# A change to a kernel

A Trainium2 kernel in raw Bass. Each change is traced through the code before it is run; then its result is given, and at the end why.

## The inputs

From the reference program:

~~~python
D_MODEL = 2048
BATCH = 1
SEQ = 256
DEPTH = 2
N_A = DEPTH // 2
N_B = DEPTH - N_A
MEM_LEN = 256
RET_HEADS = 8
RET_DK = D_MODEL // 16
RET_DV = 2 * RET_DK
RET_CHUNK = 128
RET_THETA_BASE = 10000.0
DIL_CONFIG = ((128, 1), (512, 4), (2048, 16))
DIL_HEADS = 16
DIL_DH = D_MODEL // 16
DIL_BLOCK = 128
MEM_HEADS = 4
MEM_DH = D_MODEL // 8
EPS = 1e-6
RET_QK_W = RET_HEADS * RET_DK
RET_V_W = RET_HEADS * RET_DV
DIL_W = DIL_HEADS * DIL_DH
MEM_W = MEM_HEADS * MEM_DH
MIX_W_A = RET_V_W + MEM_W
MIX_W_B = DIL_W + MEM_W
IN_W_A = 2 * RET_QK_W + 2 * RET_V_W + 2 * MEM_W
IN_W_B = len(DIL_CONFIG) * DIL_W + DIL_W + 2 * MEM_W
KV_W = 2 * len(DIL_CONFIG) * DIL_W
GRID_W = 64
CTX_LEN = 256
N_MIXERS = 4
ROPE_BASE = 10000.0
NEG_INF = -1e30
BLOCK = 128
HEAD_DIM = 128
SWA_HEADS = D_MODEL // HEAD_DIM
SWA_KV_HEADS = SWA_HEADS // 4
SWA_WINDOW = BLOCK
SWA_WIDTH = SWA_HEADS * HEAD_DIM
SWA_IN = SWA_WIDTH + 2 * SWA_KV_HEADS * HEAD_DIM + SWA_WIDTH
MLA_Q_RANK = 512
def setup_inputs(seed=0):
    out = dict(first_inputs(seed))
    for name, value in second_inputs(seed + 1).items():
        if name != "x":
            out[name + "_2"] = value
    return out
def setup_inputs(seed=0):
    import zlib
    import numpy as np
    out = dict(_drawn_inputs(seed))
    spreads = {}
    factors = {'norm_a': 3.068,
     'norm_b': 8.0,
     'mem_norm_g': 8.0,
     'kv_norm_g': 8.0,
     'final_norm_g': 2.904,
     'ctx_2': 3.542,
     'norm_g_2': 8.0,
     'ada_b_2': 7.628,
     'swa_q_g_2': 8.0,
     'swa_k_g_2': 8.0,
     'swa_sink_2': 8.0,
     'mla_qa_g_2': 8.0,
     'mla_kva_g_2': 8.0,
     'mla_w_qb_2': 3.466,
     'mla_qn_nope_g_2': 8.0,
     'mla_qn_pe_g_2': 8.0,
     'mla_kn_nope_g_2': 8.0,
     'mla_kn_pe_g_2': 8.0}
    for name, (base, spread) in spreads.items():
        noise = np.random.default_rng([zlib.crc32(name.encode()), seed]).standard_normal(out[name].shape)
        drawn = base * np.exp(spread * noise) if base else spread * noise
        out[name] = __import__('jax').numpy.asarray(drawn.astype(out[name].dtype))
    for name, factor in factors.items():
        out[name] = (out[name] * factor).astype(out[name].dtype)
    return out
~~~

## The kernel

This version passes the check below. Parts that the changes do not touch are left out, as marked.

~~~python
import math
from contextlib import ExitStack
import numpy as np
import concourse.bass as bass
from concourse import mybir
F32 = mybir.dt.float32
F32R = mybir.dt.float32r
I32 = mybir.dt.int32
ALU = mybir.AluOpType
ACT = mybir.ActivationFunctionType
AX = mybir.AxisListType
P = 128
D = 2048
KD = D // P
SEQ = 256
TT = SEQ // P
NB = 512
EPS = 1e-6
RING = 4
CK = 2
KSTEP = CK * P
RET_HEADS, RET_DK, RET_DV = 8, 128, 256
MEM_HEADS, MEM_DH = 4, 256
MEM_W = MEM_HEADS * MEM_DH
# ... lines 25 to 28 left out
MIX_W = D + MEM_W
# ... lines 30 to 72 left out
def at(index, add=0, div=1, mul=1):
# ... lines 74 to 78 left out
def later(index, n, reg=None, stride=0):
# ... lines 80 to 84 left out
        self.halves, self.width = halves, width
# ... lines 86 to 107 left out
def build(nc, a, out):
    ctx = ExitStack()
    with ctx:
# ... lines 111 to 113 left out
        def sem(name):
            if name not in sems:
                sems[name] = ctx.enter_context(nc.semaphore(name))
            return sems[name]
# ... lines 118 to 122 left out
        proj = sb("proj", [P, 20 * NB])
# ... lines 124 to 128 left out
        small = sb("small", [P, 112])
        magic = sb("magic", [P, 16], I32)
        work = sb("work", [P, 5120])
# ... lines 132 to 137 left out
        psum = ctx.enter_context(nc.psum_tensor("psum", [P, 8, NB], F32))
        flat = psum[:, :, :].rearrange("p b n -> p (b n)")
        mix_dram = nc.dram_tensor("mix_dram", (2, SEQ, MIX_W), F32, kind="Internal").ap()
        ada_dram = nc.dram_tensor("ada_dram", (2, 2, 3 * D), F32, kind="Internal").ap()
# ... lines 142 to 228 left out
        def load_chunk(sp, p, ch, b, k, c):
            slot = ch[0] % RING
            col = p.column(b, 0 if c is None else c)
            if ch[0] >= RING:
                sp.wait_ge(lo_ready, at(ch, 1 - RING))
                if not k and not isinstance(col, int):
                    sp.sem_inc(paced, 1)
            src = p.weight[k * KSTEP:(k + 1) * KSTEP, bass.ds(col, p.width)]
            sp.dma_start(raw[:, slot, :, 0:p.width], src.rearrange("(u p) n -> p u n", p=P)).then_inc(raw_in[slot], 16)
# ... lines 238 to 269 left out
        def fill_load(sp, name, c=None):
# ... lines 271 to 282 left out
            if used[1]:
                sp.sem_inc(paced, 1)
        def fill_multiply(pe, name, c=None):
            for n in range(ABLK):
# ... lines 287 to 289 left out
                for k in range(ACH):
                    pe.wait_ge(raw_in[k % RING], at((split_at[0] + used[0] + RING + k,
                                                     split_at[1] + used[1]), RING, RING, 16))
                    for u in range(CK):
                        last = nc.tensor.matmul(psum[0:2, 2 * pair, :], condT[:, k * CK + u, :],
                                                raw[:, k % RING, u, :], start=(k == 0 and u == 0),
                                                stop=(k == ACH - 1 and u == CK - 1))
                    last.then_inc(ada_used, 1)
        def fill_take(act, name, c=None):
            for n in range(ABLK):
# ... lines 300 to 307 left out
                act.dma_start(ada_dram[layer, :, bass.ds(block * NB, NB)], astage[:, :]).then_inc(ada_stored, 16)
# ... lines 309 to 335 left out
        def multiply(pe, name, operands, c=None, prep=None):
            p = prods[name]
            if prep is not None:
                ph, src, tiles = prep
# ... lines 340 to 342 left out
            for b, ch, g, _ in p.loop(pe, turn_of(p, c), prep is not None):
                for k in range(p.chunks):
                    slot = (ch[0] + k) % RING
                    if prep is not None and isinstance(b, int) and b == 0:
                        if k:
                            prep_pe(pe, ph, src, range(min(4 + rate * (k - 1), groups), min(4 + rate * k, groups)))
                        pe.wait_ge(tiles_split, before[ph] + per_chunk * (k + 1))
                    pe.wait_ge(lo_ready, at(ch, k + 1))
                    for half in range(p.halves):
# ... lines 352 to 354 left out
                        for t in range(TT):
                            for u in range(CK):
                                passes = operands(k * CK + u, half, t)
                                for n, (left, right) in enumerate(passes):
                                    last = nc.tensor.matmul(
# ... lines 360 to 362 left out
                        if k == p.chunks - 1 and half < p.halves - 1:
                            last.then_inc(first_half_done, 1)
                    last.then_inc(split_free, 1)
# ... lines 366 to 370 left out
        def take_copy(dst, halves=1, func=ACT.Copy):
            def take(b, ch, g, h, p):
                for half in range(halves):
# ... lines 374 to 376 left out
                    parts, tiles, width = to.shape[0], to.shape[1], to.shape[2]
# ... lines 378 to 401 left out
        def rsqrt(x, n):
            dve, y, h, t = nc.vector, small[:, 64:64 + n], small[:, 80:80 + n], small[:, 96:96 + n]
            x = x[:, 0:n]
            dve.tensor_scalar(x, x, EPS, None, ALU.add)
            dve.drain()
            dve.tensor_scalar(y.bitcast(I32), x.bitcast(I32), 1, None, ALU.logical_shift_right)
            dve.tensor_scalar(h, x, 0.5, None, ALU.mult)
            dve.drain()
            dve.tensor_tensor(y.bitcast(I32), magic[:, 0:n], y.bitcast(I32), ALU.subtract)
            dve.drain()
            steps = 3
            for n in range(steps):
                dve.tensor_tensor(t, y, y, ALU.mult)
                dve.drain()
                dve.tensor_tensor(t, t, h, ALU.mult)
                dve.drain()
                dve.scalar_tensor_tensor(out=y, in0=t, scalar=1.5, in1=y, op0=ALU.subtract, op1=ALU.mult)
                dve.drain()
            dve.tensor_scalar(x, y, (-1.0) ** steps, None, ALU.mult)
            dve.drain()
        def row_scale(src, scr, tiles, width):
            dve = nc.vector
            for t in range(tiles):
                dve.tensor_tensor_reduce(scr(t), src(t), src(t), 1.0 / width, 0.0, ALU.mult, ALU.add,
                                         small[:, t:t + 1])
            dve.drain()
            rsqrt(small[:, 0:tiles], tiles)
# ... lines 429 to 463 left out
        def rotate(lo, hi, cos, sin, shape, scr):
# ... lines 465 to 470 left out
            for to, x, w in ((t[0], lo, cos), (t[1], hi, sin), (t[2], lo, sin), (t[3], hi, cos)):
                dve.tensor_tensor(to, x, w, ALU.mult)
            dve.drain()
            dve.tensor_tensor(lo, t[0], t[1], ALU.subtract)
            dve.tensor_tensor(hi, t[2], t[3], ALU.add)
            dve.drain()
        rows_ready, tiles_turned = sem("rows_ready"), sem("tiles_turned")
        tiles_hi, tiles_split = sem("tiles_hi"), sem("tiles_split")
        preps = (("memn0", KD), ("xn0", KD), ("mixa", MIX_W // P), ("memn1", KD), ("xn1", KD), ("kvn", KD),
                 ("mixb", MIX_W // P), ("swa", 2 * KD), ("mixs", 2 * KD), ("mla", 2 * KD), ("cqn", 4), ("ckvn0", 2), ("ckvn1", 2), ("mixm", KD))
# ... lines 481 to 487 stand in the diff
            for g in groups:
                if g == 0:
                    pe.wait_ge(rows_ready, rows_of(ph))
                if before[ph] + g >= 4:
                    pe.wait_ge(tiles_split, before[ph] + g - 3)
                for kk in range(2):
                    for t in range(TT):
                        cols = slice(kk * SEQ + t * P, kk * SEQ + (t + 1) * P)
                        last = nc.tensor.transpose(psum[:, 4 + (before[ph] + g) % 4, cols], src(t, 2 * g + kk),
                                                   ident[:, :])
                last.then_inc(tiles_turned, 1)
# ... lines 499 to 501 left out
        def prep_act(act, ph, kt, hi, gain, shift=None):
            for g in range(kt // 2):
                act.wait_ge(tiles_turned, before[ph] + g + 1)
                for kk in range(2):
                    k = 2 * g + kk
                    tile = psum[:, 4 + (before[ph] + g) % 4, kk * SEQ:(kk + 1) * SEQ]
                    scale = 1.0 if gain is None else gain(k)
# ... lines 509 to 511 left out
                    last = nc.scalar.activation(hi(k), tile, ACT.Identity, scale=scale, bias=bias)
                last.then_inc(tiles_hi, 1)
        def prep_dve(dve, ph, kt, hi, lo, gain, shift=None):
            for g in range(kt // 2):
                dve.wait_ge(tiles_hi, before[ph] + g + 1)
                for kk in range(2):
                    k = 2 * g + kk
                    tile = psum[:, 4 + (before[ph] + g) % 4, kk * SEQ:(kk + 1) * SEQ]
                    if shift is not None:
                        last = dve.tensor_tensor(lo(k), shifted_scr(ph, g, kk), hi(k).bitcast(F32), ALU.subtract)
                    elif gain is not None:
                        last = dve.scalar_tensor_tensor(out=lo(k), in0=tile, scalar=gain(k),
                                                        in1=hi(k).bitcast(F32), op0=ALU.mult, op1=ALU.subtract)
                    else:
                        last = dve.tensor_tensor(lo(k), tile, hi(k).bitcast(F32), ALU.subtract)
# ... lines 527 to 539 stand in the diff
                if n >= 4:
                    pe.wait_ge(sem(f"{ph}_tcopied"), at(index, n - 3))
                col = 0
                for src in sources:
                    d = src.shape[1]
                    last = nc.tensor.transpose(psum[0:d, bank, col:col + P], src, ident[:, :])
                    col += P
                last.then_inc(sem(f"{ph}_tturned"), 1)
        def turn_act(act, ph, groups, index=(0, [])):
            for n, (sources, dst) in enumerate(groups):
                act.wait_ge(sem(f"{ph}_tturned"), at(index, n + 1))
                d = sources[0].shape[1]
                nc.scalar.activation(dst, psum[0:d, 4 + n % 4, 0:len(sources) * P], ACT.Copy)\
                    .then_inc(sem(f"{ph}_tcopied"), 1)
        def att_pe(pe, ph, units, probs, probsT, index=(0, [])):
            def scores(n):
                for left, right, col, start, stop in units[n]["qk"]:
                    width = right.shape[1]
                    base = 2 * NB * (n % 2) + col
                    last = nc.tensor.matmul(flat[:, base:base + width], left, right, start=start, stop=stop)
                last.then_inc(sem(f"{ph}_scores"), 1)
            scores(0)
            scores(1)
            for n, unit in enumerate(units):
                keys = len(unit["v"])
                pe.wait_ge(sem(f"{ph}_probs"), at(index, n + 1))
                for j in range(keys):
                    last = nc.tensor.transpose(flat[:, 4 * NB + j * P:4 * NB + (j + 1) * P],
                                               probs[n % 2][:, j * P:(j + 1) * P], ident[:, :])
                last.then_inc(sem(f"{ph}_probsT"), 1)
                if n + 2 < len(units):
                    scores(n + 2)
                pe.wait_ge(sem(f"{ph}_pcopied"), at(index, n + 1))
                if n >= 2:
                    pe.wait_ge(sem(f"{ph}_taken"), at(index, n - 1))
                for j, v in enumerate(unit["v"]):
                    last = nc.tensor.matmul(psum[:, 6 + n % 2, 0:v.shape[1]], probsT[:, j * P:(j + 1) * P], v,
                                            start=(j == 0), stop=(j == keys - 1))
                last.then_inc(sem(f"{ph}_output"), 1)
            pe.wait_ge(sem(f"{ph}_taken"), at(index, len(units)))
        def att_act(act, ph, units, probs, probsT, masked, index=(0, [])):
            def exps(n):
                unit = units[n]
                width = len(unit["v"]) * P
                act.wait_ge(sem(f"{ph}_bias"), at(index, n + 1))
                bias = small[:, 34 + n % 2:35 + n % 2]
                src = flat[:, 2 * NB * (n % 2):2 * NB * (n % 2) + width] if unit["mask"] is None \
                    else masked[n % 2][:, 0:width]
                last = nc.scalar.activation(probs[n % 2][:, 0:width], src, ACT.Exp, bias=bias, scale=unit["scale"],
                                            accum_out=small[:, 36 + n % 4:37 + n % 4])
                if unit["sink"] is not None:
                    last = nc.scalar.activation(small[:, 56 + n % 4:57 + n % 4], unit["sink"], ACT.Exp, bias=bias)
                last.then_inc(sem(f"{ph}_probs"), 1)
            exps(0)
            for n, unit in enumerate(units):
                if n + 1 < len(units):
                    exps(n + 1)
                width = len(unit["v"]) * P
                act.wait_ge(sem(f"{ph}_probsT"), at(index, n + 1))
                nc.scalar.activation(probsT[:, 0:width], flat[:, 4 * NB:4 * NB + width], ACT.Copy)\
                    .then_inc(sem(f"{ph}_pcopied"), 1)
        def att_dve(dve, ph, units, masked, index=(0, []), between=()):
            def bias(n):
                unit = units[n]
                width = len(unit["v"]) * P
                top = small[:, 32 + n % 2:33 + n % 2]
                dve.wait_ge(sem(f"{ph}_scores"), at(index, n + 1))
                src = flat[:, 2 * NB * (n % 2):2 * NB * (n % 2) + width]
# ... lines 608 to 616 left out
                if unit["sink"] is None:
                    last = dve.tensor_scalar(neg, top, -unit["scale"], None, ALU.mult)
                else:
                    last = dve.tensor_scalar(neg, top, -unit["scale"], unit["nsink"], ALU.mult, ALU.min)
                last.then_inc(sem(f"{ph}_bias"), 1)
            def finish(n):
# ... lines 623 to 625 left out
                dve.wait_ge(sem(f"{ph}_output"), at(index, n + 1))
# ... lines 627 to 634 left out
                dve.scalar_tensor_tensor(out=unit["out"], in0=psum[:, 6 + n % 2, 0:dv], scalar=inv, in1=unit["gate"],
                                         op0=ALU.mult, op1=ALU.mult).then_inc(sem(f"{ph}_taken"), 1)
# ... lines 637 to 645 left out
        def unit(qk, v, scale, gate, to, mask=None, sink=None, nsink=None):
            return {"qk": qk, "v": v, "scale": scale, "gate": gate, "out": to, "mask": mask, "sink": sink,
# ... lines 648 to 651 left out
        side3 = side[:, :].rearrange("p (t n) -> p t n", t=TT)
        p_rows = [proj[:, t * D:(t + 1) * D] for t in range(4)]
# ... lines 654 to 660 stand in the diff
                mem_turns.append(([x[:, t, h * MEM_DH + d * P:h * MEM_DH + (d + 1) * P] for d in range(2)
                                   for t in range(TT)], xT[:, h].rearrange("p d n -> p (d n)")))
        mem_units = [unit([(mem_qT[:, h, d, t * P:(t + 1) * P], mem_kT[:, h, d, :], 0, d == 0, d == 1)
                           for d in range(2)],
                          [side3[:, j, MEM_W + h * MEM_DH:MEM_W + (h + 1) * MEM_DH] for j in range(TT)],
                          MEM_DH ** -0.5, mem_qg[:, t, MEM_W + h * MEM_DH:MEM_W + (h + 1) * MEM_DH],
                          mem_out[:, t, h * MEM_DH:(h + 1) * MEM_DH])
                     for h in range(MEM_HEADS) for t in range(TT)]
        RW = 6 * NB
        RH = 4
        ret_x = proj[:, 0:TT * RW].rearrange("p (t n) -> p t n", t=TT)
        ret_qT = proj[:, 6144:7168].rearrange("p (h n) -> p h n", h=RH)
        ret_kT = proj[:, 7168:8192].rearrange("p (h n) -> p h n", h=RH)
        ret_out = proj[:, 8192:10240].rearrange("p (t n) -> p t n", t=TT)
# ... lines 675 to 708 left out
        ST = 2 * TT
# ... lines 710 to 721 left out
        def swa_units(c):
            units = []
            for h in range(4):
                for t in range(ST):
                    keys = slice(0, 2 * SEQ) if t < TT else slice(SEQ, 2 * SEQ)
                    tiles = range(ST) if t < TT else range(TT, ST)
# ... lines 728 to 788 left out
        def cut(rows):
            return lambda t, k: rows(t)[:, k * P:(k + 1) * P]
# ... lines 791 to 795 left out
        x_row = lambda t: xres[:, t, :]
        s_row = lambda t: side3[:, t, :]
        n_row = lambda t: p_rows[t]
        n_row2 = lambda t: p_rows[2 + t]
        mix_x = proj[:, 0:TT * MIX_W].rearrange("p (t n) -> p t n", t=TT)
        gates = [proj[:, 0:D], proj[:, D:2 * D]]
# ... lines 802 to 808 stand in the diff
            def turn(names, c, follow, follow_c=None):
                for n, name in enumerate(names):
# ... lines 811 to 818 left out
            for n, (turns, names, _) in enumerate(phases):
                follow = phases[n + 1][1][0] if n + 1 < len(phases) else None
                follow_c = 0 if follow is not None and phases[n + 1][0] > 1 else None
                if turns == 1:
                    turn(names, None, follow, follow_c)
# ... lines 824 to 831 left out
        def _(pool):
            token_rows = lambda ap: ap.rearrange("(t p) n -> p t n", p=P)
            pool.dma_start(ident[:, :], a["t_ident"]).then_inc(sem("consts_in"), 16)
            for name, row, n in GAINS:
                src = a[name]
                if len(src.shape) == 2:
                    src = src.rearrange("a n -> (a n)")
                pool.dma_start(grow[row:row + n // P, :], src.rearrange("(k p) -> k p", p=P))\
# ... lines 840 to 842 left out
            pool.dma_start(side3[:, :, :], token_rows(a["mem"][0])).then_inc(sem("mem_in"), 16)
            pool.dma_start(xres[:, :, :], token_rows(a["x"][0])).then_inc(sem("x_in"), 16)
            pool.wait_ge(sem("gains_turned"), 1)
            def store(ph, count, src, row, col, width):
                pool.wait_ge(sem(f"{ph}_taken"), count)
                dst = mix_dram[row, :, bass.ds(col, width)]
                pool.dma_start(token_rows(dst), src).then_inc(sem(f"{ph}_stored"), 16)
            def mix_in(ph, stores, tiles):
                for name, count in stores:
# ... lines 852 to 865 stand in the diff
            with pool.Fori(0, 4) as c:
                store("dil", c * 8 + 8, dil_out[:, :, :], 0, c * NB, NB)
            mix_in("mixb", (("mem1", 1), ("dil", 4)), [(0, mix_x, MIX_W)])
            pool.dma_start(side3[:, :, :], token_rows(a["ctx_2"][0])).then_inc(sem("ctx_in"), 16)
            pool.wait_ge(tiles_split, split_of("mixb", MIX_W // P))
            pool.dma_start(fgain, a["final_norm_g"].unsqueeze(0).partition_broadcast(P)).then_inc(sem("fgain_in"), 16)
            def ada_in(layer):
                pool.wait_ge(ada_stored, 16 * ada_blocks[layer])
                src = ada_dram[layer].rearrange("v (k p) -> v k p", p=P)
                for v in range(2):
                    pool.dma_start(arow[32 * v:32 * v + 32, :], src[v, 0:32, :]).then_inc(sem("arow_in"), 16)
# ... lines 877 to 887 left out
            pool.wait_ge(tiles_split, split_of("swa", 2 * KD))
            row = lambda ap, n: ap.unsqueeze(0).partition_broadcast(P) if len(ap.shape) == 1 else ap
            for dst, src in ((wk(2560, 1024), a["t_swa"]), (wk(3584, 256), a["t_swar"]),
                             (swa_gain[0], row(a["swa_q_g_2"][0], P)), (swa_gain[1], row(a["swa_k_g_2"][0], P)),
                             (swa_sink, row(a["swa_sink_2"][0], P))):
                pool.dma_start(dst, src).then_inc(sem("swa_tables"), 16)
# ... lines 894 to 900 left out
            pool.wait_ge(tiles_split, split_of("mixs", 2 * KD))
            gates_in(0, 2)
            ada_in(1)
            pool.wait_ge(tiles_split, split_of("mla", 2 * KD))
            for dst, src in ((mla_gqn, row(a["mla_qn_nope_g_2"][0], P)), (mla_gqp, row(a["mla_qn_pe_g_2"][0], P)),
                             (mla_gkn, row(a["mla_kn_nope_g_2"][0], P)), (mla_gkp, row(a["mla_kn_pe_g_2"][0], P)),
                             (wk(4480, 128), a["t_mlar"])):
                pool.dma_start(dst, src).then_inc(sem("mla_tables"), 16)
# ... lines 909 to 911 left out
            pool.dma_start(token_rows(out[0]), xres[:, :, :]).then_inc(sem("out_stored"), 16)
            pool.wait_ge(sem("out_stored"), 16)
        @block.scalar
        def _(act):
            def blocks_in(dst, halves=1):
                return take_copy(dst, halves)
            def silu_in(dst, halves=1):
                return take_copy(dst, halves, ACT.Silu)
            def settled(ph):
                act.drain().then_inc(sem(f"{ph}_blocks"), 1)
            cols_of = lambda x3, add=0: (lambda b, half: x3[:, 2 * half:2 * half + TT, bass.ds(b * NB + add, NB)])
            act.wait_ge(sem("turned0"), 1)
            nc.scalar.activation(gcols[:, :], psum[:, 4, 0:GROWS], ACT.Copy).then_inc(sem("gains_turned"), 1)
            nc.scalar.activation(condT[:, :, :], psum[:, 5, 0:32].rearrange("p (v k) -> p k v", v=2), ACT.Silu)\
                .then_inc(sem("cond_ready"), 1)
            act.wait_ge(sem("gains_turned"), 1)
            for n in range(RING):
# ... lines 929 to 936 stand in the diff
                ph = f"mem{layer}"
                settled(ph)
                fill_take(act, f"memg{layer}")
                turn_act(act, ph, mem_turns)
# ... lines 941 to 947 stand in the diff
                        split(act, round_hi, "ret_g", silu_in(cols_of(ret_x, 4 * NB)), c)
                        settled("ret")
                        fill_take(act, "ret_g", c)
                        turn_act(act, "ret", ret_turns, (0, [(c, 4)]))
                        settled("ret")
                        for n in range(8):
                            act.wait_ge(sem("ret_output"), at((n, [(c, 8)]), 1))
                            nc.scalar.activation(ret_scr[:, 0:RET_DV], psum[:, 6 + n % 2, 0:RET_DV], ACT.Square,
                                                 accum_out=small[:, 48 + n:49 + n])
# ... lines 957 to 962 stand in the diff
                        split(act, round_hi, "dil_q", blocks_in(cols_of(dil_x, 6 * NB)), c)
                        split(act, round_hi, "dil_g", silu_in(cols_of(dil_x, 9 * NB)), c)
# ... lines 965 to 971 left out
                mix = "mixa" if layer == 0 else "mixb"
                prep_act(act, mix, MIX_W // P, mix_of(ahi, bhi), None)
# ... lines 974 to 979 stand in the diff
            settled("swak")
            turn_act(act, "swak", swa_kturns)
            settled("swak")
            with act.Fori(0, 4) as c:
# ... lines 984 to 987 left out
                settled("swa")
                fill_take(act, "swa_g", c)
                turn_act(act, "swa", swa_qturns, (0, [(c, 4)]))
                settled("swa")
# ... lines 992 to 997 stand in the diff
            split(act, round_hi, "mla_kv", blocks_in(lambda b, half: mla_ckv[:, 2 * half:2 * half + TT, :], 2))
            settled("mlal")
# ... lines 1000 to 1006 left out
            for c in range(2):
                split(act, round_hi, "mla_kvb", blocks_in(cols_of(lat), 2), c)
                settled("mla")
                for pair in range(4):
                    turn_act(act, "mla", mla_turns(c, pair), (16 * c + 4 * pair, []))
                    settled("mla")
                    att_act(act, "mla", mla_units(c, pair), mla_probs, mla_probsT, None, (16 * c + 4 * pair, []))
# ... lines 1014 to 1016 left out
        def _(dve):
            dve.memset(magic[:, :], 0x5F3759DF)
            for n in range(RING):
# ... lines 1020 to 1031 stand in the diff
                ph = f"mem{layer}"
                att_dve(dve, ph, mem_units, None)
                if layer == 0:
                    dve.wait_ge(sem("ret_tables"), 32)
                    dve.sem_inc(sem("ret_free"), 1)
                    with dve.Fori(0, 2) as c:
                        for name in ("ret_qk", "ret_v", "ret_g"):
                            split(dve, rest_lo, name, None, c)
                        dve.wait_ge(sem("ret_blocks"), c * 2 + 1)
                        for t in range(TT):
                            x = ret_x[:, t, 0:2 * NB].rearrange("p (h s n) -> p h s n", h=2 * RH, s=2)
                            cs, sn = (w[:, t].unsqueeze(1).to_broadcast([P, 2 * RH, RET_DK // 2])
                                      for w in (ret_cos, ret_sin))
                            rotate(x[:, :, 0], x[:, :, 1], cs, sn, [P, 2 * RH, RET_DK // 2], ret_scr)
                        dve.drain().then_inc(sem("ret_rotated"), 1)
                        def decayed(h):
                            dve.wait_ge(sem("ret_scores"), at((h, [(c, RH)]), 1))
                            s = ret_s[h % 2]
                            dec = ret_decay[:, bass.ds(c * RH + h, 1)].rearrange("p a n -> p (a n)")
                            dve.tensor_tensor(s[:, 0:SEQ], psum[:, h % 2, 0:SEQ], dec, ALU.mult)
                            dve.tensor_tensor(s[:, SEQ:SEQ + P], psum[:, h % 2, SEQ:SEQ + P], dec[:, 0:P], ALU.mult)\
                                .then_inc(sem("ret_decayed"), 1)
                        def gated(n):
                            h, t = n // TT, n % TT
                            cols = slice(h * RET_DV, (h + 1) * RET_DV)
                            dve.wait_ge(sem("ret_square"), at((n, [(c, 8)]), 1))
                            dve.tensor_tensor(ret_out[:, t, cols], psum[:, 6 + n % 2, 0:RET_DV],
                                              ret_x[:, t, 4 * NB + h * RET_DV:4 * NB + (h + 1) * RET_DV],
                                              ALU.mult).then_inc(sem("ret_taken"), 1)
                        dve.wait_ge(sem("ret_free"), c + 1)
                        decayed(0)
                        for h in range(RH):
                            if h + 1 < RH:
                                decayed(h + 1)
                            gated(2 * h)
                            gated(2 * h + 1)
                        dve.drain()
                        ss = small[:, 48:56]
                        dve.tensor_scalar(ss, ss, 1.0 / RET_DV, None, ALU.mult)
                        dve.drain()
                        rsqrt(ss, 8)
                        for t in range(TT):
                            o = ret_out[:, t, :].rearrange("p (h n) -> p h n", h=RH)
# ... lines 1075 to 1085 stand in the diff
                        split(dve, rest_lo, "dil_kv", None, c)
                        split(dve, rest_lo, "dil_q", None, c)
                        split(dve, rest_lo, "dil_g", None, c)
                        for pair in range(2):
# ... lines 1090 to 1100 stand in the diff
                dve.scalar_tensor_tensor(out=x_row(t), in0=x_row(t), scalar=small[:, t:t + 1], in1=fgain,
                                         op0=ALU.mult, op1=ALU.mult)
            dve.drain()
            def modulation(layer):
# ... lines 1105 to 1107 left out
                for v in range(2):
                    dve.tensor_tensor(acols[:, v, :], acols[:, v, :], psum[:, 4, 64:96], ALU.add)
                dve.drain()
                for v in range(2):
                    dve.scalar_tensor_tensor(out=acols[:, v, 16:32], in0=acols[:, v, 16:32], scalar=1.0,
                                             in1=gcols[:, 64 + 16 * layer:80 + 16 * layer], op0=ALU.add,
# ... lines 1114 to 1121 stand in the diff
                for v in range(n):
                    dve.tensor_tensor(gates[v], gates[v], proj[:, n * D:(n + 1) * D], ALU.add)
                dve.drain()
            modulation(0)
            dve.wait_ge(sem("ctx_in"), 16)
            modulated("swa")
# ... lines 1128 to 1142 left out
            dve.sem_inc(sem("swa_free"), 1)
            with dve.Fori(0, 4) as c:
# ... lines 1145 to 1148 left out
                for n, sign in enumerate((1.0, -1.0)):
                    dve.tensor_scalar(swa_sinks[:, 4 * n:4 * n + 4], swa_sink[:, bass.ds(c * 4, 4)], sign, None,
                                      ALU.mult)
                dve.drain().then_inc(sem("swa_rows"), 1)
                att_dve(dve, "swa", swa_units(c), swa_masked, (0, [(c, 16)]))
# ... lines 1154 to 1164 stand in the diff
                split(dve, rest_lo, name)
            dve.wait_ge(sem("mlal_blocks"), 1)
            dve.wait_ge(sem("mla_tables"), 80)
            for ph, src, tiles, width in (("cqn", lambda t: mla_cq[:, t], TT, MLA_QR),
                                          ("ckvn0", lambda t: mla_ckv[:, t, 0:MLA_KVR], TT, MLA_KVR),
                                          ("ckvn1", lambda t: mla_ckv[:, TT + t, 0:MLA_KVR], TT, MLA_KVR)):
# ... lines 1171 to 1177 stand in the diff
                     mla_scr)
            dve.drain().then_inc(sem("mlap_rows"), 1)
# ... lines 1180 to 1185 left out
            def pair_norm(c, pair):
                h = 8 * c + 2 * pair
                pieces, col, start = [], 8, 0
# ... lines 1189 to 1221 left out
            for c in range(2):
# ... lines 1223 to 1226 left out
                for pair in range(4):
                    steps = pair_norm(c, pair + 1) if pair < 3 else ()
# ... lines 1229 to 1235 stand in the diff
            dve.drain().then_inc(sem("x_done"), 1)
        @block.tensor
        def _(pe):
            for free in bank_free:
                pe.sem_inc(free, 1)
# ... lines 1241 to 1245 left out
            for layer in range(2):
                multiply(pe, f"memkv{layer}", of_a, prep=(f"memn{layer}", cut(n_row), KD))
                multiply(pe, f"memq{layer}", of_a, prep=(f"xn{layer}", cut(n_row), KD))
# ... lines 1249 to 1255 left out
                if layer == 0:
                    with pe.Fori(0, 2) as c:
# ... lines 1258 to 1269 left out
                        for h in range(RH):
                            if h + 1 < RH:
                                products(h + 1)
                            pe.wait_ge(sem("ret_decayed"), at((h, [(c, RH)]), 1))
                            s = ret_s[h % 2]
                            v = [ret_x[:, j, 2 * NB + h * RET_DV:2 * NB + (h + 1) * RET_DV] for j in range(TT)]
                            for t in range(TT):
# ... lines 1277 to 1280 left out
                                last = nc.tensor.matmul(o, s[:, t * P:(t + 1) * P], v[0], start=True, stop=t == 0)
                                if t:
                                    last = nc.tensor.matmul(o, s[:, SEQ:SEQ + P], v[1], start=False, stop=True)
                                last.then_inc(sem("ret_output"), 1)
                else:
                    prep_pe(pe, "kvn", cut(n_row), range(KD // 2))
                    prepared(pe, "kvn", KD)
                    with pe.Fori(0, 4) as c:
# ... lines 1289 to 1293 left out
                        for pair in range(2):
                            turn_pe(pe, "dil", dil_turns(pair), (6 * pair, [(c, 12)]))
                            pe.wait_ge(sem("dil_blocks"), at((pair, [(c, 3)]), 2))
# ... lines 1297 to 1303 stand in the diff
                pe.wait_ge(sem("ada_ready"), layer + 1)
            modulated(0)
            multiply(pe, "swa_kv", of_ab, prep=("swa", cut_both, 2 * KD))
# ... lines 1307 to 1309 left out
            with pe.Fori(0, 4) as c:
# ... lines 1311 to 1314 left out
                turn_pe(pe, "swa", swa_qturns, (0, [(c, 4)]))
                pe.wait_ge(sem("swa_blocks"), c * 2 + 2)
                att_pe(pe, "swa", swa_units(c), swa_probs, swa_probsT, (0, [(c, 16)]))
# ... lines 1318 to 1355 left out
~~~

## The check

Each version is built for the chip and then run in the instruction-level simulator with its race detector on. The run must end, and the outputs must be finite and agree with the reference within bounds. A version can fail by a data race, a semaphore race, a deadlock, NaN or inf, wrong values, a read of memory that it has not written, or a refusal by the build. The simulator fills memory that was never written with NaN and refuses most reads of bytes that still belong to an earlier tile. The race detector takes semaphore waits and drains, with what follows from them, as order. Queue order serves between TensorE's matmuls and transposes, except in the row-tile case below; on another engine it does not order a compute instruction's write after an earlier compute instruction's read, whatever the distance. It also counts as data races, when nothing orders them, two engines on one PSUM bank and 32-partition quadrant, reads included; two matmuls from different row tiles of one tiling mode into one bank and quadrant; and two Pool instructions in which different Q7 cores both read or both write the same 16 partitions, the cores being counted from each operand's start partition. A wait on an engine's compute instruction covers its earlier compute instructions. Most reads of SBUF or PSUM bytes last written under another tensor's name are refused, padding included.

## Change 1, to the kernel above

~~~diff
--- before.py
+++ after.py
@@ -481,7 +481,7 @@
         order = {ph: n for n, (ph, kt) in enumerate(preps)}
         before = {ph: sum(k // 2 for _, k in preps[:n]) for n, (ph, kt) in enumerate(preps)}
         def rows_of(ph):
-            return order[ph] + 1
+            return 2 * (order[ph] + 1)
         def split_of(ph, kt):
             return before[ph] + kt // 2
         def prep_pe(pe, ph, src, groups):
@@ -527,13 +527,28 @@
                 last.then_inc(tiles_split, 1)
         def prepared(pe, ph, kt):
             pe.wait_ge(tiles_split, split_of(ph, kt))
-        def norm_rows(dve, src, dst, tiles=TT, width=D, ready=True):
-            row_scale(src, dst, tiles, width)
-            for t in range(tiles):
-                dve.tensor_scalar(dst(t), src(t), small[:, t:t + 1], None, ALU.mult)
-            last = dve.drain()
-            if ready:
-                last.then_inc(rows_ready, 1)
+        norms = ("memn0", "xn0", "memn1", "xn1", "kvn", "swa", "mla")
+        def norm_dve(dve, ph, pieces):
+            n = len(pieces)
+            for i, (src, dst) in enumerate(pieces):
+                dve.tensor_tensor_reduce(dst, src, src, 1.0 / D, 0.0, ALU.mult, ALU.add, small[:, i:i + 1])
+            dve.wait_ge(sem("norm_sums"), norms.index(ph) + 1)
+            dve.tensor_scalar(small[:, n:2 * n], small[:, n:2 * n], 1.0 / D, None, ALU.mult)
+            dve.drain()
+            rsqrt(small[:, 0:2 * n], 2 * n)
+            dve.sem_inc(sem("norm_scales"), 1)
+            for i, (src, dst) in enumerate(pieces):
+                dve.tensor_scalar(dst, src, small[:, i:i + 1], None, ALU.mult)
+            dve.drain().then_inc(rows_ready, 1)
+        def norm_act(act, ph, pieces):
+            n = len(pieces)
+            for i, (src, dst) in enumerate(pieces):
+                nc.scalar.activation(dst, src, ACT.Square, accum_out=small[:, n + i:n + i + 1])
+            act.drain().then_inc(sem("norm_sums"), 1)
+            act.wait_ge(sem("norm_scales"), norms.index(ph) + 1)
+            for i, (src, dst) in enumerate(pieces):
+                nc.scalar.activation(dst, src, ACT.Identity, scale=small[:, n + i:n + i + 1])
+            act.drain().then_inc(rows_ready, 1)
         def turn_pe(pe, ph, groups, index=(0, [])):
             for n, (sources, dst) in enumerate(groups):
                 bank = 4 + n % 4
@@ -654,7 +669,7 @@
         mem_qg = proj[:, 0:2 * D].rearrange("p (t n) -> p t n", t=TT)
         mem_qT = proj[:, 4096:6144].rearrange("p (h d n) -> p h d n", h=MEM_HEADS, d=2)
         mem_kT = proj[:, 6144:8192].rearrange("p (h d n) -> p h d n", h=MEM_HEADS, d=2)
-        mem_out = mem_qg[:, :, 0:MEM_W]
+        mem_out = side3[:, :, 0:MEM_W]
         mem_turns = []
         for h in range(MEM_HEADS):
             for x, xT in ((mem_qg, mem_qT), (side3, mem_kT)):
@@ -802,7 +817,14 @@
         grow = work[0:GROWS, 0:P]
         crow = work[0:32, 128:256]
         arow = work[0:96, 384:512]
-        fgain = proj[:, 3 * D:4 * D]
+        fgain = proj[:, 4 * D:5 * D]
+        def cut_mixa(t, k):
+            turn = RH * RET_DV // P
+            if k < turn:
+                return side3[:, t, MEM_W + k * P:MEM_W + (k + 1) * P]
+            if k < 2 * turn:
+                return ret_out[:, t, (k - turn) * P:(k - turn + 1) * P]
+            return side3[:, t, k * P - D:(k + 1) * P - D]
         block = ctx.enter_context(nc.Block())
         @block.sync
         def _(sp):
@@ -852,14 +874,14 @@
                     pool.wait_ge(sem(f"{name}_stored"), 16 * count)
                 for row, dst, width in tiles:
                     pool.dma_start(dst, token_rows(mix_dram[row, :, 0:width])).then_inc(sem(f"{ph}_in"), 16)
-            store("mem0", 8, mem_out, 0, D, MEM_W)
+            pool.wait_ge(sem("mem0_taken"), 8)
             pool.dma_start(wk(0, 2048), a["t_decay"]).then_inc(sem("ret_tables"), 16)
             pool.dma_start(wk(2048, 256), a["t_ret"]).then_inc(sem("ret_tables"), 16)
-            with pool.Fori(0, 2) as c:
-                pool.wait_ge(sem("ret_normed"), c + 1)
-                pool.dma_start(token_rows(mix_dram[0, :, bass.ds(c * 1024, 1024)]), ret_out[:, :, :])\
-                    .then_inc(sem("ret_stored"), 16)
-            mix_in("mixa", (("mem0", 1), ("ret", 2)), [(0, mix_x, MIX_W)])
+            pool.wait_ge(sem("ret_normed"), 1)
+            pool.dma_start(side3[:, :, MEM_W:D], ret_out[:, :, :]).then_inc(sem("ret_moved"), 16)
+            pool.wait_ge(sem("ret_moved"), 16)
+            pool.sem_inc(sem("ret_free"), 1)
+            pool.wait_ge(tiles_split, split_of("mixa", MIX_W // P))
             pool.dma_start(side3[:, :, :], token_rows(a["mem"][0])).then_inc(sem("mem_in"), 16)
             store("mem1", 8, mem_out, 0, D, MEM_W)
             pool.dma_start(wk(3840, 1152), a["t_dil"]).then_inc(sem("dil_tables"), 16)
@@ -929,8 +951,15 @@
                 round_hi(act, (n, []), (n, []))
             probs, probsT = two(0, 768), wk(1536, 768)
             for layer in range(2):
+                act.wait_ge(sem("mem_in"), 16 * (layer + 1))
+                norm_act(act, f"memn{layer}", [(s_row(1), n_row(1))])
                 prep_act(act, f"memn{layer}", KD, tile_of(ahi), gain_cols(0))
                 split(act, round_hi, f"memkv{layer}", blocks_in(cols_of(side3)))
+                if layer == 0:
+                    act.wait_ge(sem("x_in"), 16)
+                else:
+                    act.wait_ge(sem("x_summed"), 1)
+                norm_act(act, f"xn{layer}", [(x_row(1), n_row(1))])
                 prep_act(act, f"xn{layer}", KD, tile_of(ahi), gain_cols(16 + 16 * layer))
                 split(act, round_hi, f"memq{layer}", blocks_in(cols_of(mem_qg)))
                 split(act, round_hi, f"memg{layer}", silu_in(cols_of(mem_qg, MEM_W)))
@@ -941,7 +970,7 @@
                 settled(ph)
                 att_act(act, ph, mem_units, probs, probsT, None)
                 if layer == 0:
-                    act.wait_ge(sem("mem0_stored"), 16)
+                    act.wait_ge(sem("mem0_taken"), 8)
                     with act.Fori(0, 2) as c:
                         split(act, round_hi, "ret_qk", blocks_in(cols_of(ret_x)), c)
                         split(act, round_hi, "ret_v", blocks_in(cols_of(ret_x, 2 * NB)), c)
@@ -957,6 +986,7 @@
                             act.drain().then_inc(sem("ret_square"), 1)
                 else:
                     act.wait_ge(sem("mem1_stored"), 16)
+                    norm_act(act, "kvn", [(x_row(1), n_row(1))])
                     prep_act(act, "kvn", KD, tile_of(bhi), gain_cols(48))
                     with act.Fori(0, 4) as c:
                         split(act, round_hi, "dil_kv", blocks_in(cols_of(dil_x)), c)
@@ -974,6 +1004,8 @@
                 split(act, round_hi, "out_a" if layer == 0 else "out_b")
             def modulated(ph):
                 prep_act(act, ph, 2 * KD, both_of(ahi, bhi), ada_scale, ada_shift)
+            act.wait_ge(sem("ctx_in"), 16)
+            norm_act(act, "swa", [(s_row(t), n_row2(t)) for t in range(TT)])
             act.wait_ge(sem("ada_ready"), 1)
             modulated("swa")
             split(act, round_hi, "swa_kv", blocks_in(cols_of(swa_kv), 2))
@@ -992,6 +1024,8 @@
                 att_act(act, "swa", swa_units(c), swa_probs, swa_probsT, swa_masked, (0, [(c, 16)]))
             prep_act(act, "mixs", 2 * KD, both_of(ahi, bhi), None)
             split(act, round_hi, "out_s")
+            act.wait_ge(sem("x_summed"), 3)
+            norm_act(act, "mla", [(s_row(t), n_row2(t)) for t in range(TT)])
             act.wait_ge(sem("ada_ready"), 2)
             modulated("mla")
             split(act, round_hi, "mla_q", blocks_in(lambda b, half: mla_cq))
@@ -1020,12 +1054,12 @@
                 rest_lo(dve, (n, []), (n, []))
             for layer in range(2):
                 dve.wait_ge(sem("mem_in"), 16 * (layer + 1))
-                norm_rows(dve, s_row, n_row)
+                norm_dve(dve, f"memn{layer}", [(s_row(0), n_row(0))])
                 prep_dve(dve, f"memn{layer}", KD, tile_of(ahi), tile_of(alo), gain_cols(0))
                 split(dve, rest_lo, f"memkv{layer}")
                 if layer == 0:
                     dve.wait_ge(sem("x_in"), 16)
-                norm_rows(dve, x_row, n_row)
+                norm_dve(dve, f"xn{layer}", [(x_row(0), n_row(0))])
                 prep_dve(dve, f"xn{layer}", KD, tile_of(ahi), tile_of(alo), gain_cols(16 + 16 * layer))
                 split(dve, rest_lo, f"memq{layer}")
                 split(dve, rest_lo, f"memg{layer}")
@@ -1075,11 +1109,9 @@
                             last = dve.tensor_tensor(o, o, small[:, 48 + t:56:TT].unsqueeze(2)
                                                      .to_broadcast([P, RH, RET_DV]), ALU.mult)
                         dve.drain().then_inc(sem("ret_normed"), 1)
-                        dve.wait_ge(sem("ret_stored"), c * 16 + 16)
-                        dve.sem_inc(sem("ret_free"), 1)
                 else:
                     dve.wait_ge(sem("mem1_stored"), 16)
-                    norm_rows(dve, x_row, n_row)
+                    norm_dve(dve, "kvn", [(x_row(0), n_row(0))])
                     prep_dve(dve, "kvn", KD, tile_of(bhi), tile_of(blo), gain_cols(48))
                     dve.wait_ge(sem("dil_tables"), 16)
                     with dve.Fori(0, 4) as c:
@@ -1090,11 +1122,12 @@
                             att_dve(dve, "dil", dil_units(pair), dil_masked, (4 * pair, [(c, 8)]))
                         dve.wait_ge(sem("dil_stored"), c * 16 + 16)
                 mix = "mixa" if layer == 0 else "mixb"
-                dve.wait_ge(sem(f"{mix}_in"), 16)
-                dve.sem_inc(rows_ready, 1)
+                if layer == 1:
+                    dve.wait_ge(sem("mixb_in"), 16)
+                dve.sem_inc(rows_ready, 2)
                 prep_dve(dve, mix, MIX_W // P, mix_of(ahi, bhi), mix_of(alo, blo), None)
                 split(dve, rest_lo, "out_a" if layer == 0 else "out_b", take_add([xres]))
-                dve.drain()
+                dve.drain().then_inc(sem("x_summed"), 1)
             dve.wait_ge(sem("fgain_in"), 16)
             row_scale(x_row, n_row, TT, D)
             for t in range(TT):
@@ -1114,8 +1147,7 @@
                                              op1=ALU.mult)
                 dve.drain().then_inc(sem("ada_ready"), 1)
             def modulated(ph):
-                norm_rows(dve, x_row, n_row, ready=False)
-                norm_rows(dve, s_row, n_row2)
+                norm_dve(dve, ph, [(x_row(t), n_row(t)) for t in range(TT)])
                 prep_dve(dve, ph, 2 * KD, both_of(ahi, bhi), both_of(alo, blo), ada_scale, ada_shift)
             def add_gates(arrived, n):
                 dve.wait_ge(sem("gates_in"), 16 * arrived)
@@ -1154,11 +1186,11 @@
                 dve.wait_ge(sem("swa_stored"), c * 32 + 32)
                 dve.sem_inc(sem("swa_free"), 1)
             dve.wait_ge(sem("mixs_in"), 32)
-            dve.sem_inc(rows_ready, 1)
+            dve.sem_inc(rows_ready, 2)
             prep_dve(dve, "mixs", 2 * KD, both_of(ahi, bhi), both_of(alo, blo), None)
             add_gates(3, 2)
             split(dve, rest_lo, "out_s", take_add([xres, side3], gates))
-            dve.drain()
+            dve.drain().then_inc(sem("x_summed"), 1)
             modulation(1)
             modulated("mla")
             for name in ("mla_q", "mla_kv", "mla_g"):
@@ -1171,7 +1203,7 @@
                 row_scale(src, lambda t: mla_scr[:, t * MLA_QR:t * MLA_QR + width], tiles, width)
                 for t in range(tiles):
                     dve.tensor_scalar(src(t), src(t), small[:, t:t + 1], None, ALU.mult)
-                dve.drain().then_inc(rows_ready, 1)
+                dve.drain().then_inc(rows_ready, 2)
             head_norm([mla_ckv[:, :, MLA_KVR:MLA_KVR + MLA_ROPE]], MLA_ROPE, mla_gkp, mla_scr)
             for t in range(TT):
                 rope(mla_ckv[:, t, MLA_KVR:MLA_KVR + MLA_ROPE].unsqueeze(1), 1, t, MLA_ROPE // 2, mla_cos, mla_sin,
@@ -1229,7 +1261,7 @@
                     for step in steps[:1]:
                         step()
                     att_dve(dve, "mla", mla_units(c, pair), None, (16 * c + 4 * pair, []), steps[1:])
-            dve.sem_inc(rows_ready, 1)
+            dve.sem_inc(rows_ready, 2)
             prep_dve(dve, "mixm", KD, tile_of(ahi), tile_of(alo), None)
             add_gates(5, 1)
             split_last(dve, rest_lo, "out_m", take_add([xres], gates))
@@ -1297,7 +1329,7 @@
                             att_pe(pe, "dil", dil_units(pair), dil_probs, dil_probsT, (4 * pair, [(c, 8)]))
                 mix = "mixa" if layer == 0 else "mixb"
                 multiply(pe, "out_a" if layer == 0 else "out_b", of_mix,
-                         prep=(mix, cut(lambda t: mix_x[:, t]), MIX_W // P))
+                         prep=(mix, cut_mixa if layer == 0 else cut(lambda t: mix_x[:, t]), MIX_W // P))
             def modulated(layer):
                 pe.wait_ge(sem("arow_in"), 48 * (layer + 1))
                 nc.tensor.transpose(psum[:, 4, 0:96], arow, ident[0:96, 0:96]).then_inc(sem("ada_turned"), 1)
~~~

### Trace

1. The hunks, in order.
 - `rows_of` doubles its target on `rows_ready`.
 - `norm_rows` gives way to `norm_dve` and `norm_act`, using `small[:, 0:2n]`, `norm_sums`, `norm_scales` and two `rows_ready` increments.
 - `mem_out` moves from `mem_qg` to `side3[:, :, 0:MEM_W]`.
 - `fgain` moves to `proj[:, 8192:10240]`, and `cut_mixa` is added.
 - Pool drops the `mem0` and `ret` stores and the `mixa` load. It copies `ret_out` to `side3[:, :, 1024:2048]` (`ret_moved`), increments `ret_free`, and waits for the `mixa` split before the second `mem` load.
 - ACT gains norms for memn, xn, kvn, swa and mla, with waits on `mem_in`, `x_in`, `x_summed` and `ctx_in`; one wait becomes `mem0_taken`.
 - DVE calls `norm_dve`, loses the `ret_stored` wait, raises its single `rows_ready` increments to 2 and increments `x_summed`.
 - PE uses `cut_mixa`.

2. Counts on `rows_ready`. In `preps` order the targets are memn0 2, xn0 4, mixa 6, memn1 8, xn1 10, kvn 12, mixb 14, swa 16, mixs 18, mla 20, cqn 22, ckvn0 24, ckvn1 26, mixm 28. Norm phases get 1 from DVE and 1 from ACT; mixa, mixb, mixs, the three latent norms and mixm get 2 from DVE. The totals agree. Can one engine increment twice and meet a target alone? ACT reaches its next norm only past `prep_act`, which waits on `tiles_turned` for every group, and PE produces those only after the current target. DVE is held by `tiles_hi` in the same way. For swa, ACT's early increment follows `prep_act` of mixb, so target 14 was already met. Every increment below a target is needed to meet it, so the suspicion closes.

3. The handshake with n=1. DVE reduces row tile 0 into `small[:, 0]`; ACT squares tile 1 with its sum into `small[:, 1]`, drains and increments `norm_sums`. DVE waits for index+1, scales column 1 by 1/2048 and drains. That drain also covers the reduction of column 0. `rsqrt(small[:, 0:2], 2)` ends in a drain before `dve.sem_inc(sem("norm_scales"), 1)`. ACT then scales tile 1. With n=2 the columns are 0..3; the scratch at 64, 80 and 96 and `magic` are 16 wide. Indices run 0..6 in the same order on both engines, with one incrementer per semaphore. DVE's reduction already carries 1/D, and only ACT's columns get the extra factor, so the arithmetic agrees.

4. Is the scratch write to `dst` followed by the final write ordered? On DVE the drains lie between, and on ACT `act.drain()` does. ACT's `scale=small[...]` reads end in a drain whose increment PE needs, and DVE comes back through `tiles_hi` before rewriting `small`. At swa, ACT writes columns 2 and 3 while DVE's final norm uses 0 and 1 through `row_scale`. No byte is shared.

5. Source rows on ACT. memn waits for `mem_in` at 16 and 32. xn0 waits for `x_in`; xn1 waits for `x_summed` at 1, which DVE's drain raises after `out_a` is added. kvn reads `xres` unchanged since then; the next `take_add` needs PE's later `out_b`. mla reads `side3` after `x_summed` 3: increments come from layer 0, layer 1 and `out_s`, in that order. This closes these reads.

6. Destinations on ACT. `n_row(1)` is proj 2048..4095. At xn0 the memn0 transposes that read it are done, since `prep_act` waited for all `tiles_turned`. At kvn the gates in `mem_qg` are last read by DVE before `mem1_taken`, and `mem1_stored` follows that. At swa, `n_row2` covers proj 4096..8191, which overlaps `mix_x` (0..6143); PE's mixb transposes are covered by `prep_act`. DVE's concurrent final norm writes 0..4095 and reads `fgain` at 8192..10239, which is exactly clear of ACT; the old place at 6144..8191 would have overlapped. At mla, `add_gates(3, 2)` reads proj 4096..6143 on DVE, before the drain that makes `x_summed` 3.

7. `mem_out` in `side3` columns 0..1023. These held K, which PE transposes into `mem_kT` before attention, `settled` separating the two. V is read at 1024..2047. DVE writes `mem_out` only after `output`, so no read of K remains. ACT's `ret_x` overwrites the gates after `mem0_taken` 8, which covers 4 heads times 2 tiles. Every DVE gate read is done by then.

8. The ret loop. At c=0, DVE's own `ret_free` increment meets 1. Pool waits for `ret_normed` 1, copies [128, 2, 1024] into `side3[:, :, 1024:2048]`, waits for `ret_moved` 16, then increments `ret_free` to 2. At c=1 DVE waits for 2 before `decayed(0)` and any `gated` write to `ret_out`. Could pool's increment meet the first wait? It depends on `ret_normed`, which comes after that wait. V in those columns is dead, because pool already passed `mem0_taken` 8. The rotation at c=1 runs beside the copy but touches `ret_x` and `ret_scr`. proj is filled by the ret buffers up to 10240, so `ret_scr` seems to lie elsewhere; its definition is left out.

9. `cut_mixa`: `turn` is 1024/128=8. k=0 reads `side3` at 1024, k=7 at 1920; k=8 reads `ret_out` at 0, k=15 at 896; k=16 reads `side3` at 0, k=23 at 896. This matches the old layout of ret turn 0, ret turn 1, mem. PE waits for 6 on `rows_ready`, given by DVE after its drain at c=1, and DVE had already seen pool's copy land through `ret_free` 2. The Trainium skill's DMA page says only the full completion count means the data has landed, and `ret_moved` 16 is that count.

10. Reload of `side3`. Pool waits for `split_of("mixa", 24)`, after every mixa transpose, before writing `mem`. In layer 1, `mix_in("mixb", ...)` waits for `mem1_stored` before `ctx` overwrites `mem_out`. Both orders hold.

11. Deadlock: ACT's swa norm stalls for `norm_scales` 6, which follows DVE's `modulation(0)`. That needs `arow_in`, itself after `ada_stored`. ACT formerly waited for `ada_ready` at the same place, so no ACT fill can be pending behind it. mla is alike with `ada_ready` 2. `small[:, n+i:n+i+1]` is a legal [P, 1] scale operand.

12. The riskiest new access is ACT's swa norm into proj 4096..8191 beside DVE's final norm; the move of `fgain` and the `tiles_turned` waits close it. The ret copy closes through `ret_free` 2. No certain fault stands; the residue is left-out users of the removed semaphores and the increment of 2 on a drain. The forecast is a pass.

Verdict before the run: it passes the check (chance of passing: 80 in 100).

### Result

The version passed the check.

## Why change 1 passed

A near version failed with a data race:

~~~text
RaceCondition: Single-core race (core 0)
WRITE(work) without proper synchronization with prior op WRITE(work) that updates ret_tables to 16, but this WRITE only waited on ret_tables >= 0. The prior op is SDMA packets on SWDGE queue 0 (qPoolDynamic) engines 0,1,2,3,4,5,6,7,8,9,10,11,12,13,14,15 (#12 on engine 0).
Prior Instruction I-2579 :  PL DMACopy wait:S[gains_turned]>=1 out=[dt.float32@work_set:[[5120, 128], [1, 2048]]] in=[dt.float32@in_t_decay_set:[[2048, 128], [1, 2048]]] queue=qPoolDynamic mode=Copy oob_is_err=True cce_op=AluOpType.bypass single_packet=False ant_dge_precooked=False  update:S[ret_tables]+=16
[cut]
~~~

From that version to this one:

~~~diff
--- before.py
+++ after.py
@@ -875,8 +875,11 @@
                 for row, dst, width in tiles:
                     pool.dma_start(dst, token_rows(mix_dram[row, :, 0:width])).then_inc(sem(f"{ph}_in"), 16)
+            pool.wait_ge(sem("mem0_taken"), 8)
             pool.dma_start(wk(0, 2048), a["t_decay"]).then_inc(sem("ret_tables"), 16)
             pool.dma_start(wk(2048, 256), a["t_ret"]).then_inc(sem("ret_tables"), 16)
             pool.wait_ge(sem("ret_normed"), 1)
-            pool.dma_start(side3[:, :, MEM_W:D], ret_out[:, :, :]).then_inc(sem("ret_free"), 16)
+            pool.dma_start(side3[:, :, MEM_W:D], ret_out[:, :, :]).then_inc(sem("ret_moved"), 16)
+            pool.wait_ge(sem("ret_moved"), 16)
+            pool.sem_inc(sem("ret_free"), 1)
             pool.wait_ge(tiles_split, split_of("mixa", MIX_W // P))
             pool.dma_start(side3[:, :, :], token_rows(a["mem"][0])).then_inc(sem("mem_in"), 16)
@@ -1065,5 +1068,5 @@
                 if layer == 0:
                     dve.wait_ge(sem("ret_tables"), 32)
-                    dve.sem_inc(sem("ret_free"), 16)
+                    dve.sem_inc(sem("ret_free"), 1)
                     with dve.Fori(0, 2) as c:
                         for name in ("ret_qk", "ret_v", "ret_g"):
@@ -1090,5 +1093,5 @@
                                               ret_x[:, t, 4 * NB + h * RET_DV:4 * NB + (h + 1) * RET_DV],
                                               ALU.mult).then_inc(sem("ret_taken"), 1)
-                        dve.wait_ge(sem("ret_free"), c * 16 + 16)
+                        dve.wait_ge(sem("ret_free"), c + 1)
                         decayed(0)
                         for h in range(RH):
~~~

The easiest place to break was the start of the retention block on the Pool queue. The old `store("mem0", 8, mem_out, 0, D, MEM_W)` carried a wait inside it: `store` begins with `pool.wait_ge(sem(f"{ph}_taken"), count)`. Removing the store removes that wait, and the table load into `wk(0, 2048)` would then be held only by earlier waits. The change puts back `pool.wait_ge(sem("mem0_taken"), 8)`.

The near version lacks that line. Its message shows I-2579, the `t_decay` copy into `work` columns 0 to 2047, waiting only on `gains_turned` >= 1, and a later write to `work` that waited on `ret_tables` >= 0, so not on that copy. The part of the message that is printed does not name the later writer. It is likely memory attention, whose `probs` and `probsT` (`two(0, 768), wk(1536, 768)`) appear to overlap those columns; the definitions of `wk` and `two` are left out.

With the wait, eight `mem0_taken` increments come after every `mem0` output product, hence after the probabilities and their copies. `ret_moved` 16 before `ret_free` orders the copy out of `ret_out` before the second turn's writes to `ret_out`.

On a chip. No chip run of this version is shown, and a pass in the simulator leaves that open.

The trace in hindsight. The forecast was right, but the deciding wait was never tested for the table loads. Step 7 used `mem0_taken` for ACT's `ret_x` and step 8 for V in `side3`; no step asked what keeps `t_decay` off the attention's `work` columns, and step 12 ranked ACT's `swa` norm beside DVE's final norm as the riskiest access. Step 8's ordering of the copy does hold: `ret_free` is 1 at the first wait and 2 only after `ret_moved` reaches 16. Step 11's "no ACT fill can be pending behind it" rests on the old order of waits and left-out lines; the pass settles it for the simulator. Step 8 left `ret_scr` open, and the pass showed no race there. Recounted `rows_ready` targets, 2 to 28, are right.

To carry over. When a change deletes a store helper that waits before its DMA, list every later DMA on that queue which relied on the hidden wait, and check that an explicit wait replaces it before buffers are reused.
